# A change to a kernel

A Trainium2 kernel in Tile for eight cores. Each change is traced through the code before it is run; then its result is given, and at the end why.

## The inputs

From the reference program:

~~~python
D_MODEL = 2048
BATCH = 1
SEQ = 512
DEPTH = 1
RW_HEADS = 16
RW_HEAD = 64
RW_DIM = RW_HEADS * RW_HEAD
DECAY_LORA = 96
ICLR_LORA = 96
GATE_LORA = 256
GN_EPS = 64e-5
ATT_HEADS = 16
ATT_KV_HEADS = 4
ATT_GROUP = ATT_HEADS // ATT_KV_HEADS
ATT_HEAD = 64
ATT_Q_DIM = ATT_HEADS * ATT_HEAD
ATT_KV_DIM = ATT_KV_HEADS * ATT_HEAD
WINDOW = 128
BLOCK = 128
D_FF = 5632
CONV_W = 3
RMS_EPS = 1e-6
NEG_BIG = -1e30
RW_SHIFT_COLS = 3 * RW_DIM + DECAY_LORA + ICLR_LORA + GATE_LORA
ATT_COLS = ATT_Q_DIM + 2 * ATT_KV_DIM
GATE_COLS = 2 * D_MODEL
IN_COLS = RW_SHIFT_COLS + ATT_COLS + GATE_COLS
kernel_name = "hybrid_rwkv7_swa_gated_convffn"
_drawn_inputs = setup_float32
def setup_float32(seed: int = 0) -> dict:
    key = jax.random.key(0)
    ks = jax.random.split(key, 26)
    f32 = jnp.float32
    L = DEPTH
    nrm = lambda k, shape, s: jax.random.normal(k, shape, f32) * s
    return {
        "x": nrm(ks[0], (BATCH, SEQ, D_MODEL), 1.0),
        "norm1_g": 1.0 + nrm(ks[1], (L, D_MODEL), 0.02),
        "w_in": nrm(ks[2], (L, D_MODEL, IN_COLS), D_MODEL ** -0.5),
        "rw_mu": jax.random.uniform(ks[3], (L, RW_SHIFT_COLS), f32),
        "rw_w0": jax.random.uniform(ks[4], (L, RW_DIM), f32, -6.0, -1.0),
        "rw_w2": nrm(ks[5], (L, DECAY_LORA, RW_DIM), 0.1 * DECAY_LORA ** -0.5),
        "rw_a0": nrm(ks[6], (L, RW_DIM), 0.5),
        "rw_a2": nrm(ks[7], (L, ICLR_LORA, RW_DIM), ICLR_LORA ** -0.5),
        "rw_g2": nrm(ks[8], (L, GATE_LORA, RW_DIM), GATE_LORA ** -0.5),
        "rw_k_k": 0.85 + nrm(ks[9], (L, RW_DIM), 0.02),
        "rw_k_a": 1.0 + nrm(ks[10], (L, RW_DIM), 0.02),
        "rw_r_k": nrm(ks[11], (L, RW_HEADS, RW_HEAD), 0.1),
        "rw_gn_w": 1.0 + nrm(ks[12], (L, RW_DIM), 0.02),
        "rw_gn_b": nrm(ks[13], (L, RW_DIM), 0.02),
        "q_norm_g": 1.0 + nrm(ks[14], (L, ATT_HEAD), 0.02),
        "k_norm_g": 1.0 + nrm(ks[15], (L, ATT_HEAD), 0.02),
        "attn_sinks": nrm(ks[16], (L, ATT_HEADS), 0.5),
        "w_branch": nrm(ks[17], (L, RW_DIM + ATT_Q_DIM, D_MODEL), RW_DIM ** -0.5),
        "w_out": nrm(ks[18], (L, D_MODEL, D_MODEL), D_MODEL ** -0.5),
        "norm2_g": 1.0 + nrm(ks[19], (L, D_MODEL), 0.02),
        "w_up": nrm(ks[20], (L, D_MODEL, 2 * D_FF), D_MODEL ** -0.5),
        "conv_w": nrm(ks[21], (L, CONV_W, 2 * D_FF), CONV_W ** -0.5),
        "conv_b": nrm(ks[22], (L, 2 * D_FF), 0.02),
        "w_down": nrm(ks[23], (L, D_FF, D_MODEL), D_FF ** -0.5),
    }
def setup_float32(seed=0):
    import zlib
    import numpy as np
    out = dict(_drawn_inputs(seed))
    spreads = {}
    factors = {'norm1_g': 4.031,
     'rw_w2': 64.0,
     'rw_k_k': 200.0,
     'rw_k_a': 8.0,
     'rw_gn_w': 200.0,
     'rw_gn_b': 200.0,
     'q_norm_g': 200.0,
     'k_norm_g': 200.0,
     'attn_sinks': 31.4,
     'norm2_g': 32.272,
     'conv_b': 32.296}
    for name, (base, spread) in spreads.items():
        noise = np.random.default_rng([zlib.crc32(name.encode()), seed]).standard_normal(out[name].shape)
        drawn = base * np.exp(spread * noise) if base else spread * noise
        out[name] = __import__('jax').numpy.asarray(drawn.astype(out[name].dtype))
    for name, factor in factors.items():
        out[name] = (out[name] * factor).astype(out[name].dtype)
    return out
def setup_inputs():
    return {k: jnp.asarray(v).astype(jnp.bfloat16) for k, v in setup_float32(0).items()}
~~~

## The kernel

This version passes the check below. Parts that the changes do not touch are left out, as marked.

~~~python
import math
import numpy as np
import ml_dtypes
import concourse.bass as bass
from concourse import mybir
BF = mybir.dt.bfloat16
F32 = mybir.dt.float32
ALU = mybir.AluOpType
ACT = mybir.ActivationFunctionType
AX = mybir.AxisListType
G8 = [list(range(8))]
CORES = ("core_a", "core_b", "hbm")
NEG = -1e30
T = 512
HT = 256
LN_C = -0.5 * math.exp(-0.5)
def input_shard_spec():
    last2 = (None, CORES)
    last3 = (None, None, CORES)
    mid3 = (None, CORES, None)
    return {
        "w_branch": last3, "w_out": last3, "w_down": last3,
        "rw_w0": last2, "rw_a0": last2, "rw_k_k": last2, "rw_k_a": last2,
        "rw_gn_w": last2, "rw_gn_b": last2, "rw_r_k": mid3,
        "rw_w2": last3, "rw_a2": last3, "rw_g2": last3,
        "attn_sinks": last2, "norm2_g": last2,
    }
def _consts():
    p = np.arange(128)
    same = (p[:, None] // 64) == (p[None, :] // 64)
    eye = np.eye(128)
    strict_t = (same & (p[:, None] < p[None, :])).astype(float)
    incl_t = (same & (p[:, None] <= p[None, :])).astype(float)
    strict = strict_t.T
    blk = same.astype(float)
    cb = np.concatenate(
        [eye, strict_t, incl_t, strict_t, incl_t, strict, blk, blk / 64.0, eye - blk / 64.0, np.ones((128, 128)), blk[:, [0, 64]]],
        axis=1,
    ).astype(ml_dtypes.bfloat16)
    d = (128 + p[:, None] - np.arange(256)[None, :]).astype(np.float32)
    ok = (d >= 0) & (d < 128)
    slopes = np.exp2(-8.0 * np.arange(1, 17, dtype=np.float32) / 16).astype(np.float32)
    al = np.where(ok[None], -slopes[:, None, None] * d[None], np.float32(NEG)).astype(np.float32)
    al = al.reshape(8, 2, 128, 256).transpose(0, 2, 1, 3).reshape(8 * 128, 512).copy()
    return cb, al, eye.astype(np.float32)
def kernel(tc, ins, outs):
    nc = tc.nc
    V, S, P, TE, SY = nc.vector, nc.scalar, nc.gpsimd, nc.tensor, nc.sync
    pid = SY.partition_id()
    kvh = pid // 2
    cb_np, al_np, eye_np = _consts()
    cb_d = nc.inline_tensor(cb_np, name="constbf")
    al_d = nc.inline_tensor(al_np, name="alibi")
    ey_d = nc.inline_tensor(eye_np, name="eyef")
    win = ins["w_in"][0].rearrange("(k p) c -> p k c", p=128)
    wup = ins["w_up"][0].rearrange("(k p) c -> p k c", p=128)
    with (
        tc.sbuf_pool(name="keep", bufs=1) as kp,
        tc.psum_pool(name="mm", bufs=3) as pmm,
        tc.psum_pool(name="rw", bufs=5) as prw,
    ):
        bp_cm = tc.sbuf_pool(name="big", bufs=1)
        bp = bp_cm.__enter__()
        def big(shape, dt, name, kb):
            return bp.tile(list(shape), dt, name=name, tag=name, offset=int(kb * 1024))
        def mmt(shape=(128, 512), dt=F32):
            return pmm.tile(list(shape), dt, tag="mm", name="mmps")
        def rwt(shape=(128, 512), dt=F32):
            return prw.tile(list(shape), dt, tag="rw", name="rwps")
        cb = kp.tile([128, 10 * 128 + 2], BF, name="cb")
        cbs = lambda i, n=1: cb[:, i * 128:(i + n) * 128]
        ident, mask4, masklow, blk, blk64, center, ones, hsel = (
            cbs(0), cbs(1, 4), cbs(5), cbs(6), cbs(7), cbs(8), cbs(9), cb[:, 10 * 128:10 * 128 + 2])
        SY.dma_start(out=cb[:], in_=cb_d[:, :])
        eyef = kp.tile([128, 128], F32, name="eyef")
        va = kp.tile([32, 128], BF, name="va")
        SY.dma_start(out=va[0:16, :], in_=ins["norm1_g"][0].rearrange("(k p) -> k p", p=128))
        xs = big([128, 4, 2048], BF, "xs", 48)
        xr = ins["x"][0].rearrange("(t p) d -> p t d", p=128)
        SY.dma_start(out=xs[:, 0, :], in_=xr[:, 0, :])
        SY.dma_start(out=xs[:, 1, :], in_=xr[:, 1, :])
        w_l = big([128, 16, 56], BF, "w_l", 88)
        SY.dma_start(out=w_l[:], in_=win[:, :, bass.ds(pid * 56 + 3072, 56)])
        w_r = big([128, 16, 128], BF, "w_r", 94)
        w_k = big([128, 16, 128], BF, "w_k", 90)
        w_v = big([128, 16, 128], BF, "w_v", 98)
        w_q = big([128, 16, 128], BF, "w_q", 80)
        w_kv = big([128, 16, 128], BF, "w_kv", 84)
        SY.dma_start(out=eyef[:], in_=ey_d[:, :])
        SY.dma_start(out=va[16:17, :], in_=ins["rw_mu"][:, bass.ds(pid * 128, 128)])
        SY.dma_start(out=va[17:18, :], in_=ins["rw_mu"][:, bass.ds(pid * 128 + 1024, 128)])
        SY.dma_start(out=va[18:19, :], in_=ins["rw_mu"][:, bass.ds(pid * 128 + 2048, 128)])
        for i, n in enumerate(["rw_w0", "rw_a0", "rw_k_k", "rw_k_a", "rw_gn_w", "rw_gn_b"]):
            SY.dma_start(out=va[19 + i:20 + i, :], in_=ins[n][:, :])
        SY.dma_start(out=va[25:26, :], in_=ins["rw_r_k"].rearrange("a h d -> a (h d)"))
        SY.dma_start(out=va[26:28, :], in_=ins["norm2_g"][0].rearrange("(k p) -> k p", p=128))
        for j in range(2):
            SY.dma_start(out=va[28:29, j * 64:j * 64 + 64], in_=ins["q_norm_g"][:, :])
            SY.dma_start(out=va[29:30, j * 64:j * 64 + 64], in_=ins["k_norm_g"][:, :])
        SY.dma_start(out=va[30:31, 0:56], in_=ins["rw_mu"][:, bass.ds(pid * 56 + 3072, 56)])
        SY.dma_start(out=va[30:31, 56:128], in_=ins["norm1_g"][:, 0:72])
        SY.dma_start(out=va[31:32, :], in_=ins["norm1_g"][:, 0:128])
        SY.dma_start(out=w_k[:], in_=win[:, :, bass.ds(pid * 128 + 1024, 128)])
        SY.dma_start(out=xs[:, 2, :], in_=xr[:, 2, :])
        SY.dma_start(out=xs[:, 3, :], in_=xr[:, 3, :])
        SY.dma_start(out=w_r[:], in_=win[:, :, bass.ds(pid * 128, 128)])
        SY.dma_start(out=w_v[:], in_=win[:, :, bass.ds(pid * 128 + 2048, 128)])
        lw2 = kp.tile([56, 2, 128], BF, name="lw2")
        la2 = kp.tile([56, 3, 128], BF, name="la2")
        lg2 = kp.tile([56, 5, 128], BF, name="lg2")
        P.memset(la2[:], 0.0)
        P.memset(lg2[:], 0.0)
        w2, a2, g2 = ins["rw_w2"][0], ins["rw_a2"][0], ins["rw_g2"][0]
        SY.dma_start(out=lw2[:, 0, :], in_=w2[0:56, :])
        SY.dma_start(out=lw2[0:40, 1, :], in_=w2[56:96, :])
        SY.dma_start(out=la2[40:56, 0, :], in_=a2[0:16, :])
        SY.dma_start(out=la2[:, 1, :], in_=a2[16:72, :])
        SY.dma_start(out=la2[0:24, 2, :], in_=a2[72:96, :])
        SY.dma_start(out=lg2[24:56, 0, :], in_=g2[0:32, :])
        SY.dma_start(out=lg2[:, 1:5, :], in_=g2[32:256, :].rearrange("(j p) c -> p j c", p=56))
        SY.dma_start(out=w_q[:], in_=win[:, :, bass.ds(pid * 128 + 3520, 128)])
        SY.dma_start(out=w_kv[:, :, 0:64], in_=win[:, :, bass.ds(kvh * 64 + 4544, 64)])
        SY.dma_start(out=w_kv[:, :, 64:128], in_=win[:, :, bass.ds(kvh * 64 + 4800, 64)])
        alb = kp.tile([128, 2, 256], F32, name="alb")
        SY.dma_start(out=alb[:].rearrange("p a b -> p (a b)"), in_=al_d[bass.ds(pid * 128, 128), :])
        snk = kp.tile([128, 2], BF, name="snk")
        SY.dma_start(out=snk[:], in_=ins["attn_sinks"][0:1, :].broadcast_to([128, 2]))
        w_b = big([128, 16, 256], BF, "w_b", 24)
        w_o = big([128, 16, 256], BF, "w_o", 32)
        SY.dma_start(out=w_b[:], in_=ins["w_branch"][0].rearrange("(k p) c -> p k c", p=128))
        SY.dma_start(out=w_o[:], in_=ins["w_out"][0].rearrange("(k p) c -> p k c", p=128))
        xo = kp.tile([128, 4, 256], BF, name="xo")
        SY.dma_start(out=xo[:], in_=xr[:, :, bass.ds(pid * 256, 256)])
        vb = kp.tile([44, 128], BF, name="vb")
        cw, cbi = ins["conv_w"][0], ins["conv_b"][0]
        for j in range(3):
            for g in range(2):
                SY.dma_start(out=vb[j * 10 + g * 5:j * 10 + g * 5 + 5, :],
                             in_=cw[j, bass.ds(pid * 704 + g * 5632, 640)].rearrange("(m c) -> m c", c=128))
                SY.dma_start(out=vb[40 + j:41 + j, g * 64:g * 64 + 64],
                             in_=cw[j:j + 1, bass.ds(pid * 704 + g * 5632 + 640, 64)])
        for g in range(2):
            SY.dma_start(out=vb[30 + g * 5:35 + g * 5, :],
                         in_=cbi[bass.ds(pid * 704 + g * 5632, 640)].rearrange("(m c) -> m c", c=128))
            SY.dma_start(out=vb[43:44, g * 64:g * 64 + 64],
                         in_=ins["conv_b"][:, bass.ds(pid * 704 + g * 5632 + 640, 64)])
        w_u0 = big([128, 8, 2, 704], BF, "w_u0", 114)
        for q in range(2):
            for g in range(2):
                SY.dma_start(out=w_u0[:, 4 * q:4 * q + 4, g, :],
                             in_=wup[:, 4 * q:4 * q + 4, bass.ds(pid * 704 + g * 5632, 704)])
        vcol = kp.tile([128, 32], F32, name="vcol")
        vps = rwt((128, 32), BF)
        TE.transpose(vps[:], va[:], ident[0:32, 0:32])
        V.tensor_copy(vcol[:], vps[:])
        g1 = lambda k: vcol[:, k:k + 1]
        mu_r, mu_k, mu_v, w0, a0, k_k, k_a, gn_w, gn_b, r_k, = [vcol[:, 16 + i:17 + i] for i in range(10)]
        n2g = lambda a: vcol[:, 26 + a:27 + a]
        kgain = vcol[:, 29:30]
        mu_l = vcol[0:56, 30:31]
        vx = kp.tile([128, 12], F32, name="vx")
        V.tensor_scalar(vx[:, 0:3], vcol[:, 16:19], -1.0, 1.0, op0=ALU.mult, op1=ALU.add)
        V.tensor_scalar(vx[:, 3:4], vcol[:, 30:31], -1.0, 1.0, op0=ALU.mult, op1=ALU.add)
        V.tensor_scalar(vx[:, 4:6], vcol[:, 19:21], 0.5, None, op0=ALU.mult)
        V.tensor_scalar(vx[:, 6:7], k_a, -1.0, 1.0, op0=ALU.mult, op1=ALU.add)
        V.tensor_scalar(vx[:, 7:8], vcol[:, 28:29], 0.125, None, op0=ALU.mult)
        om_r, om_k, om_v = vx[:, 0:1], vx[:, 1:2], vx[:, 2:3]
        om_l = vx[0:56, 3:4]
        w0h, a0h, omka, qgain = vx[:, 4:5], vx[:, 5:6], vx[:, 6:7], vx[:, 7:8]
        rmask = kp.tile([128, HT], F32, name="rmask")
        P.memset(rmask[:], 1.0)
        P.memset(rmask[:].rearrange("p (c t) -> p c t", t=64)[:, :, 0:1], 0.0)
        hT = big([128, 16, T], BF, "hT", 64)
        rstd = kp.tile([128, T], F32, name="rstd")
        ssq = kp.tile([128, 4], F32, name="ssq")
        rs4 = kp.tile([128, 4], F32, name="rs4")
        junk = big([128, 2048], BF, "junk", 106)
        onesf = kp.tile([128, 128], F32, name="onesf")
        V.memset(onesf[:], 1.0)
        mhalf = kp.tile([128, 8], F32, name="mhalf")
        V.memset(mhalf[:], -0.5)
        def rsq_bcast(src, n, scale, add, name):
            s = kp.tile([128, 8], F32, name="rsq", tag="rsq", bufs=2)
            sv = s[:, 0:2 * n]
            V.tensor_scalar(sv, src, scale, add, op0=ALU.mult, op1=ALU.add)
            P.tensor_tensor(sv, sv, mhalf[:, 0:2 * n], op=ALU.pow)
            X = kp.tile([128, 2, 2, 128], F32, name="rsx", tag="rsx", bufs=1)
            w = 128 // min(n, 2)
            for i in range(0, n, 2):
                c = min(n, 2)
                V.tensor_copy(X[:, i // 2].rearrange("p j (d t) -> p j d t", t=w),
                              sv.rearrange("p (j n) -> p j n", n=n)[:, :, i:i + c].unsqueeze(3).to_broadcast([128, 2, c, w]))
            outp = []
            for i in range(0, n, 2):
                ps = rwt((128, 2, 128))
                for j in range(2):
                    TE.transpose(ps[:, j, :], X[:, i // 2, j, :], eyef[:])
                outp.append(ps[:].rearrange("p j t -> p (j t)"))
            return outp
        def xprep(h):
            for k4 in range(4):
                ps = rwt((128, 4, HT), BF)
                for kk in range(4):
                    for j in range(2):
                        TE.transpose(ps[:, kk, j * 128:(j + 1) * 128],
                                     xs[:, 2 * h + j, (4 * k4 + kk) * 128:(4 * k4 + kk + 1) * 128], ident)
                for kk in range(4):
                    k = 4 * k4 + kk
                    dst = hT[:, k, h * HT:(h + 1) * HT]
                    if kk % 2 == 0:
                        V.tensor_scalar(dst, ps[:, kk, :], g1(k), None, op0=ALU.mult)
                    else:
                        S.activation(dst, ps[:, kk, :], ACT.Copy, scale=g1(k))
            for j in range(2):
                t = 2 * h + j
                S.activation(junk[:], xs[:, t, :], ACT.Square, accum_out=ssq[:, t:t + 1])
            (ps,) = rsq_bcast(ssq[:, 2 * h:2 * h + 2], 1, 1.0 / 2048, 1e-6, "x")
            S.copy(rstd[:, h * HT:(h + 1) * HT], ps)
        def zmm(w, h, m=128, off=0):
            ps = mmt((128, HT))
            for k in range(16):
                TE.matmul(ps[0:m, :], w[:, k, off:off + m], hT[:, k, h * HT:(h + 1) * HT], start=k == 0, stop=k == 15)
            return ps
        zb = {}
        for n in "rkvl":
            zb[n] = kp.tile([128, 1 + HT], F32, name=f"zb_{n}")
            V.memset(zb[n][:, 0:1], 0.0)
        hs = lambda h: slice(h * HT, (h + 1) * HT)
        zshift = {n: [kp.tile([128, HT], F32 if n == "k" else BF, name=f"zs_{n}{h}") for h in range(2)] for n in "rkvl"}
        def zrw(n, w, h, mu, om, m=128):
            ps = zmm(w, h, m)
            z = zb[n]
            if h:
                V.tensor_copy(z[0:m, 0:1], z[0:m, HT:HT + 1])
            V.tensor_tensor(z[0:m, 1:1 + HT], ps[0:m, :], rstd[0:m, hs(h)], op=ALU.mult)
            t = kp.tile([128, HT], F32, name="zt", tag="zt", bufs=2)
            S.activation(t[0:m, :], z[0:m, 1:1 + HT], ACT.Copy, scale=om)
            V.scalar_tensor_tensor(zshift[n][h][0:m, :], z[0:m, 0:HT], mu, t[0:m, :], op0=ALU.mult, op1=ALU.add)
            return zshift[n][h]
        def gather(out, src, pat, stream):
            with tc.collective(replica_groups=G8, shared_outs=[out], sems=1, stream=stream) as cc:
                (recv,) = cc.sems
                inc = cc.remote_dma_broadcast_einops(out, src, remote_sem=recv, repeat=pat)
                cc.wait_inc(recv, inc, acquire=[out])
        lall = [big([56, 8, HT], BF, f"lall{h}", 4 * h) for h in range(2)]
        zr, zk, zv = {}, {}, {}
        for h in range(2):
            xprep(h)
            zl = zrw("l", w_l, h, mu_l, om_l, 56)
            gather(lall[h][:], zl[0:56, :], "R p f -> S p R f", "l")
            zk[h] = zrw("k", w_k, h, mu_k, om_k)
            zr[h] = zrw("r", w_r, h, mu_r, om_r)
            zv[h] = zrw("v", w_v, h, mu_v, om_v)
        w_g = big([128, 16, 512], BF, "w_g", 90)
        SY.dma_start(out=w_g[:, :, 0:256], in_=win[:, :, bass.ds(pid * 256 + 5056, 256)])
        SY.dma_start(out=w_g[:, :, 256:512], in_=win[:, :, bass.ds(pid * 256 + 7104, 256)])
        rp_cm = tc.sbuf_pool(name="rwkv", bufs=1)
        rp = rp_cm.__enter__()
        pb = kp.tile([128, 8, 65], F32, name="pb")
        V.memset(pb[:, :, 0:1], 1.0)
        MQ = kp.tile([128, 8, 2, 128], BF, name="MQ")
        P.memset(MQ[:], 0.0)
        Hs = [None] + [kp.tile([128, 128], BF, name=f"H{c}", tag="H", bufs=3) for c in range(1, 9)]
        omine = [kp.tile([128, 2, HT], BF, name=f"omine{h}") for h in range(2)]
        orw = [big([128, 8, HT], BF, f"orw{h}", 4 * h) for h in range(2)]
        oat = [big([128, 8, HT], BF, f"oat{h}", 8 + 4 * h) for h in range(2)]
        def rf(name, dt=F32, shape=(128, HT), bufs=1):
            return rp.tile(list(shape), dt, name=name, tag=name, bufs=bufs)
        def c4(ap):
            return ap.rearrange("p (c t) -> p c t", t=64)
        def rwkv(h):
# ... lines 272 to 274 left out
            sgt = big([56, 5, HT], F32, f"sgt{h}", 48)
            S.activation(sgt[:], la[:, 3:8, :], ACT.Tanh, scale=0.5)
            sg = big([56, 5, HT], BF, f"sg{h}", 44)
            V.tensor_scalar(sg[:], sgt[:], 0.5, 0.5, op0=ALU.mult, op1=ALU.add)
            wa = rwt((128, 2, HT))
            TE.matmul(wa[:, 0, :], lw2[:, 0, :], th[:, 0, :], start=True, stop=False)
            TE.matmul(wa[:, 0, :], lw2[0:40, 1, :], th[0:40, 1, :], start=False, stop=True)
            TE.matmul(wa[:, 1, :], la2[:, 0, :], la[:, 1, :], start=True, stop=False)
            TE.matmul(wa[:, 1, :], la2[:, 1, :], la[:, 2, :], start=False, stop=False)
            TE.matmul(wa[:, 1, :], la2[0:24, 2, :], la[0:24, 3, :], start=False, stop=True)
            tw = rf("kb")
            S.activation(tw[:], wa[:, 0, :], ACT.Tanh, scale=0.5, bias=w0h)
            ta = rf("rn")
            S.activation(ta[:], wa[:, 1, :], ACT.Tanh, scale=0.5, bias=a0h)
            lw = rf("lw")
            V.tensor_scalar(lw[:], tw[:], LN_C, LN_C, op0=ALU.mult, op1=ALU.add)
            a = rf("a")
            V.tensor_scalar(a[:], ta[:], 0.5, 0.5, op0=ALU.mult, op1=ALU.add)
            L = rf("L")
            V.tensor_tensor_scan(L[:], rmask[:], lw[:], 0.0, op0=ALU.mult, op1=ALU.add)
            pbh = pb[:, 4 * h:4 * h + 4, :]
            S.activation(pbh[:, :, 1:65], c4(L[:]), ACT.Exp)
            eN = rf("eN")
            S.activation(eN[:], L[:], ACT.Exp, scale=-1.0)
            Pc, Pp, Pt = pbh[:, :, 64:65], pbh[:, :, 0:64], pbh[:, :, 1:65]
            k, r, v = zk[h], zr[h], zv[h]
            sq = rf("sq", BF)
            S.activation(sq[:], k[:], ACT.Square, scale=k_k)
            ss = rwt((128, 2, 2))
            for j in range(2):
                TE.matmul(ss[:, j, :], sq[:, j * 128:(j + 1) * 128], hsel, start=True, stop=True)
            sm4 = rf("sm4", F32, (128, 4))
            V.tensor_scalar(sm4[:], ss[:].rearrange("p j d -> p (j d)"), 1e-24, None, op0=ALU.max)
            (rn,) = rsq_bcast(sm4[:], 2, 1.0, 0.0, "k")
            kkn = rf("kkn")
            V.scalar_tensor_tensor(kkn[:], k[:], k_k, rn, op0=ALU.mult, op1=ALU.mult)
            AR = big([128, 2, HT], BF, f"AR{h}", 46.5)
            V.scalar_tensor_tensor(c4(AR[:, 0, :]), c4(kkn[:]), -1.0, Pp, op0=ALU.mult, op1=ALU.mult)
# ... lines 313 to 315 left out
            BK = big([128, 2, HT], F32, f"BK{h}", 108)
# ... lines 317 to 346 left out
            TM = big([128, 2, 4, 128], BF, f"TM{h}", 106)
            V.tensor_copy(TM[:], tmp[:])
            AT = big([128, 4, 4, 128], BF, f"AT{h}", 53)
            N = [rf("N", BF, (128, 4, 128), bufs=2)] + [None] * 5
# ... lines 351 to 400 left out
            WZ = rf("WZ", BF, (128, 4, 2, 64))
# ... lines 402 to 464 left out
        vtm = rp.tile([128, 4, 64], BF, name="vtm")
        snkf = rp.tile([128, 2], F32, name="snkf")
        V.tensor_copy(snkf[:], snk[:])
        def att(h):
            ps = zmm(w_q, h)
            qz = big([128, HT], F32, f"qz{h}", 59)
# ... lines 471 to 498 left out
            for u in range(4):
# ... lines 500 to 502 left out
                rows = slice(hd * 64, hd * 64 + 64)
                ps = rwt((128, 256))
                TE.matmul(ps[:, lo:256], qn[rows, j * 128:(j + 1) * 128], kn[rows, n * 128 - 128 + lo:(n + 1) * 128], start=True, stop=True)
                V.tensor_tensor(sc[:, u, lo:], ps[:, lo:], alb[:, hd, lo:], op=ALU.add)
                V.reduce_max(mx[:, u:u + 1], sc[:, u, lo:], axis=AX.X)
            mxa = rf("mxa", F32, (128, 2, 2))
            V.tensor_tensor(mxa[:], mx[:].rearrange("p (j d) -> p j d", d=2), snkf[:].unsqueeze(1).to_broadcast([128, 2, 2]), op=ALU.max)
            nm = rf("nm", F32, (128, 4))
            V.tensor_scalar(nm[:], mxa[:].rearrange("p j d -> p (j d)"), -1.0, None, op0=ALU.mult)
            es = rf("es", F32, (128, 2, 2))
            V.tensor_tensor(es[:], snkf[:].unsqueeze(1).to_broadcast([128, 2, 2]), mxa[:], op=ALU.subtract)
            S.activation(es[:], es[:], ACT.Exp)
            for u in range(4):
                n = 2 * h + u // 2
                lo = 0 if n else 128
                S.activation(pr[:, u, lo:], sc[:, u, lo:], ACT.Exp, bias=nm[:, u:u + 1], accum_out=den[:, u:u + 1])
            V.tensor_tensor(den[:], den[:], es[:].rearrange("p j d -> p (j d)"), op=ALU.add)
            V.reciprocal(den[:], den[:])
            for u in range(4):
                n = 2 * h + u // 2
                lo = 0 if n else 128
                V.tensor_scalar(pr[:, u, lo:], pr[:, u, lo:], den[:, u:u + 1], None, op0=ALU.mult)
                for b in range(2):
                    if n or b:
                        TE.transpose(pT_ps[:, u, b, :], pr[:, u, b * 128:(b + 1) * 128], ident)
            if h:
                S.copy(pT[:], pT_ps[:])
            else:
                S.copy(pT[:, 0:2, 1, :], pT_ps[:, 0:2, 1, :])
                S.copy(pT[:, 2:4], pT_ps[:, 2:4])
            op = rwt((128, 2, 128))
            for u in range(4):
                j, hd = u // 2, u % 2
# ... lines 536 to 542 left out
        for h in range(2):
            att(h)
        gts = [big([128, 4, HT], BF, f"gts{h}", 40 + 2 * h) for h in range(2)]
        for h in range(2):
            for m in range(4):
                ps = zmm(w_g, h, 128, m * 128)
                gz = kp.tile([128, HT], F32, name="gz", tag="zt", bufs=2)
                V.tensor_tensor(gz[:], ps[:], rstd[:, hs(h)], op=ALU.mult)
                S.activation(gz[:], gz[:], ACT.Tanh, scale=0.5)
                P.tensor_scalar(gts[h][:, m, :], gz[:], 0.5, 0.5, op0=ALU.mult, op1=ALU.add)
        rp_cm.__exit__(None, None, None)
        w_u1 = big([128, 8, 2, 704], BF, "w_u1", 64)
        for q in range(2):
            for g in range(2):
                SY.dma_start(out=w_u1[:, 4 * q:4 * q + 4, g, :],
                             in_=wup[:, 8 + 4 * q:12 + 4 * q, bass.ds(pid * 704 + g * 5632, 704)])
        w_uk = lambda k: (w_u0 if k < 8 else w_u1)[:, k % 8]
        w_mix = big([128, 16, 2, 64], BF, "w_mix", 86)
        P.tensor_copy(w_mix[:, 0:8], w_u0[:, :, :, 640:704])
        P.tensor_copy(w_mix[:, 8:16], w_u1[:, :, :, 640:704])
        w_d = big([128, 8, 6, 256], BF, "w_d", 90)
        wdr = ins["w_down"][0].rearrange("(r q) c -> q r c", r=8)
        for i in range(5):
            SY.dma_start(out=w_d[:, :, i, :], in_=wdr[i * 128:(i + 1) * 128])
        SY.dma_start(out=w_d[0:64, :, 5, :], in_=wdr[640:704])
        fp_cm = tc.sbuf_pool(name="ffn", bufs=1, reuse_waits="tile")
        fp = fp_cm.__enter__()
        ymine = [kp.tile([128, 2, HT], BF, name=f"ymine{h}") for h in range(2)]
        yall = []
        hmine = [kp.tile([128, 2, HT], BF, name=f"hmine{h}") for h in range(2)]
        hall = []
        x1T = [kp.tile([128, 2, HT], BF, name=f"x1T{h}") for h in range(2)]
        rstd2 = [kp.tile([128, HT], F32, name=f"rstd2_{h}") for h in range(2)]
        def branch(h):
            for m in range(2):
                acc = []
                for b, src in ((1, oat[h]), (0, orw[h])):
                    ps = mmt((128, HT))
                    for k in range(8):
                        TE.matmul(ps[:], w_b[:, b * 8 + k, m * 128:(m + 1) * 128], src[:, k, :], start=k == 0, stop=k == 7)
                    t = kp.tile([128, HT], F32, name="bt", tag="bt", bufs=2)
                    V.tensor_tensor(t[:], gts[h][:, 2 * b + m, :], ps[:], op=ALU.mult)
                    acc.append(t)
                V.tensor_tensor(ymine[h][:, m, :], acc[0][:], acc[1][:], op=ALU.add)
            yall.append(big([128, 8, 2, HT], BF, f"yall{h}", 16))
            gather(yall[h][:], ymine[h][:], "R p a f -> S p R a f", f"o{h}")
        def outp(h):
            sqx = kp.tile([128, 2, HT], BF, name="sqx", tag="sqx", bufs=1)
            for m in range(2):
                ps = mmt((128, HT))
                for k in range(16):
                    TE.matmul(ps[:], w_o[:, k, m * 128:(m + 1) * 128], yall[h][:, k // 2, k % 2, :], start=k == 0, stop=k == 15)
                    if k == 0:
                        for j in range(2):
                            TE.matmul(ps[:, j * 128:(j + 1) * 128], xo[:, 2 * h + j, m * 128:(m + 1) * 128], ident,
                                      start=False, stop=False)
                V.tensor_scalar(hmine[h][:, m, :], ps[:], n2g(m), None, op0=ALU.mult)
                S.activation(sqx[:, m, :], ps[:], ACT.Square)
                S.copy(x1T[h][:, m, :], ps[:])
            hall.append(big([128, 8, 2, HT], BF, f"hall{h}", 48 + 8 * h))
            gather(hall[h][:], hmine[h][:], "R p a f -> S p R a f", f"o{h}")
            sp = rwt((128, 2))
            for j in range(2):
                for m in range(2):
                    TE.matmul(sp[:, j:j + 1], sqx[:, m, j * 128:(j + 1) * 128], ones[:, 0:1], start=m == 0, stop=m == 1)
            sm = kp.tile([128, 2], F32, name="sm", tag="sm", bufs=2)
            V.tensor_copy(sm[:], sp[:])
            sall = kp.tile([128, 8, 2], F32, name="sall", tag="sall", bufs=2)
            gather(sall[:], sm[:], "R p f -> S p R f", f"s{h}")
            ssum = kp.tile([128, 2], F32, name="ssum", tag="ssum", bufs=2)
# ... lines 613 to 618 left out
        vcb = fp.tile([128, 44], F32, name="vcb")
        vps2 = rwt((128, 44), BF)
        TE.transpose(vps2[:], vb[:], ident[0:44, 0:44])
        V.tensor_copy(vcb[:], vps2[:])
        def cvec(j, m):
            if m == 10:
                c = 40 + j
            else:
                c = j * 10 + m
            return vcb[:, c:c + 1]
        halo = fp.tile([128, 11, 2], BF, name="halo")
        fmine = [fp.tile([128, 6, HT], BF, name=f"fmine{h}") for h in range(2)]
        fall = [big([128, 8, 5, HT], BF, f"fall{h}", 24 * h) for h in range(2)]
        frem = [big([64, 8, HT], BF, f"frem{h}", 24 * h + 20) for h in range(2)]
        def conv(m, h):
            ps = mmt((128, HT))
            for k in range(16):
                kr, ka = k // 2, k % 2
                rhs = hall[h][:, kr, ka, :]
                if m < 10:
                    TE.matmul(ps[:], w_uk(k)[:, m // 5, (m % 5) * 128:(m % 5 + 1) * 128], rhs, start=k == 0, stop=k == 15)
                else:
                    TE.matmul(ps[:], w_mix[:, k, :, :].rearrange("p g c -> p (g c)"), rhs, start=k == 0, stop=k == 15)
            u = fp.tile([128, 2 + HT], BF, name="u", tag="u", bufs=6)
            if h:
                V.tensor_copy(u[:, 0:2], halo[:, m, :])
            else:
                V.memset(u[:, 0:2], 0.0)
            V.tensor_tensor(u[:, 2:], ps[:], rstd2[h][:], op=ALU.mult)
            if h == 0:
                V.tensor_copy(halo[:, m, :], u[:, HT:])
            c = fp.tile([128, HT], BF, name="cv", tag="cv", bufs=4)
            c2 = fp.tile([128, HT], F32, name="cv2", tag="cv2", bufs=4)
            S.activation(c2[:], u[:, 2:], ACT.Identity, scale=cvec(2, m), bias=cvec(3, m))
            V.scalar_tensor_tensor(c2[:], u[:, 1:1 + HT], cvec(1, m), c2[:], op0=ALU.mult, op1=ALU.add)
            V.scalar_tensor_tensor(c[:], u[:, 0:HT], cvec(0, m), c2[:], op0=ALU.mult, op1=ALU.add)
            return c
        def up(h):
            for i in range(6):
                if i < 5:
                    cv = conv(i, h)
                    cg = conv(5 + i, h)
                    s = fp.tile([128, HT], BF, name="sl", tag="sl", bufs=2)
                    S.activation(s[:], cg[:], ACT.Silu)
                    V.tensor_tensor(fmine[h][:, i, :], s[:], cv[:], op=ALU.mult)
                else:
                    c = conv(10, h)
                    s = fp.tile([128, HT], BF, name="sl", tag="sl", bufs=2)
                    S.activation(s[0:64, :], c[64:128, :], ACT.Silu)
                    V.tensor_tensor(fmine[h][0:64, 5, :], s[0:64, :], c[0:64, :], op=ALU.mult)
# ... lines 669 to 678 left out
        def down(h):
            for j in range(2):
                t = 2 * h + j
                ts = slice(j * 128, (j + 1) * 128)
                ps = rwt((128, 256))
                for a in range(2):
                    TE.matmul(ps[:, a * 128:(a + 1) * 128], x1T[h][:, a, ts], ident, start=a == 0, stop=False, skip_group_check=True)
                for i in range(5):
                    for r in range(8):
# ... lines 688 to 690 left out
                om = fp.tile([128, 256], BF, name="om", tag="om", bufs=4)
# ... lines 692 to 695 left out
        for h in range(2):
            down(h)
        fp_cm.__exit__(None, None, None)
        bp_cm.__exit__(None, None, None)
~~~

## The check

Each version is built for the chip and then run in the instruction-level simulator with its race detector on. The run must end, and the outputs must be finite and agree with the reference within bounds. A version can fail by a data race, a semaphore race, a deadlock, NaN or inf, wrong values, a read of memory that it has not written, or a refusal by the build. The simulator fills memory that was never written with NaN and refuses most reads of bytes that still belong to an earlier tile. Tile gives a tile its slot at its first write; tiles of one tag take their slots in the order in which the code first writes them, while other ready work may be reordered; a deadlock over slots is found when the kernel is built.

## Change 1, to the kernel above

~~~diff
--- before.py
+++ after.py
@@ -58,6 +58,7 @@
         tc.sbuf_pool(name="keep", bufs=1) as kp,
         tc.psum_pool(name="mm", bufs=3) as pmm,
         tc.psum_pool(name="rw", bufs=5) as prw,
+        tc.manual_schedule(engines={mybir.EngineType.SP}),
     ):
         bp_cm = tc.sbuf_pool(name="big", bufs=1)
         bp = bp_cm.__enter__()
@@ -69,104 +70,96 @@
             return prw.tile(list(shape), dt, tag="rw", name="rwps")
         cb = kp.tile([128, 10 * 128 + 2], BF, name="cb")
         cbs = lambda i, n=1: cb[:, i * 128:(i + n) * 128]
-        ident, mask4, masklow, blk, blk64, center, ones, hsel = (
-            cbs(0), cbs(1, 4), cbs(5), cbs(6), cbs(7), cbs(8), cbs(9), cb[:, 10 * 128:10 * 128 + 2])
-        SY.dma_start(out=cb[:], in_=cb_d[:, :])
+        ident_t = kp.tile([128, 128], BF, name="ident")
+        ident = ident_t[:]
+        mask4, masklow, blk, blk64, center, ones, hsel = (
+            cbs(1, 4), cbs(5), cbs(6), cbs(7), cbs(8), cbs(9), cb[:, 10 * 128:10 * 128 + 2])
         eyef = kp.tile([128, 128], F32, name="eyef")
-        va = kp.tile([32, 128], BF, name="va")
-        SY.dma_start(out=va[0:16, :], in_=ins["norm1_g"][0].rearrange("(k p) -> k p", p=128))
+        vg = kp.tile([16, 128], BF, name="vg")
+        va = kp.tile([16, 128], BF, name="va")
+        V.memset(va[:], 0.0)
         xs = big([128, 4, 2048], BF, "xs", 48)
         xr = ins["x"][0].rearrange("(t p) d -> p t d", p=128)
-        SY.dma_start(out=xs[:, 0, :], in_=xr[:, 0, :])
-        SY.dma_start(out=xs[:, 1, :], in_=xr[:, 1, :])
         w_l = big([128, 16, 56], BF, "w_l", 88)
-        SY.dma_start(out=w_l[:], in_=win[:, :, bass.ds(pid * 56 + 3072, 56)])
         w_r = big([128, 16, 128], BF, "w_r", 94)
         w_k = big([128, 16, 128], BF, "w_k", 90)
         w_v = big([128, 16, 128], BF, "w_v", 98)
         w_q = big([128, 16, 128], BF, "w_q", 80)
         w_kv = big([128, 16, 128], BF, "w_kv", 84)
-        SY.dma_start(out=eyef[:], in_=ey_d[:, :])
-        SY.dma_start(out=va[16:17, :], in_=ins["rw_mu"][:, bass.ds(pid * 128, 128)])
-        SY.dma_start(out=va[17:18, :], in_=ins["rw_mu"][:, bass.ds(pid * 128 + 1024, 128)])
-        SY.dma_start(out=va[18:19, :], in_=ins["rw_mu"][:, bass.ds(pid * 128 + 2048, 128)])
-        for i, n in enumerate(["rw_w0", "rw_a0", "rw_k_k", "rw_k_a", "rw_gn_w", "rw_gn_b"]):
-            SY.dma_start(out=va[19 + i:20 + i, :], in_=ins[n][:, :])
-        SY.dma_start(out=va[25:26, :], in_=ins["rw_r_k"].rearrange("a h d -> a (h d)"))
-        SY.dma_start(out=va[26:28, :], in_=ins["norm2_g"][0].rearrange("(k p) -> k p", p=128))
-        for j in range(2):
-            SY.dma_start(out=va[28:29, j * 64:j * 64 + 64], in_=ins["q_norm_g"][:, :])
-            SY.dma_start(out=va[29:30, j * 64:j * 64 + 64], in_=ins["k_norm_g"][:, :])
-        SY.dma_start(out=va[30:31, 0:56], in_=ins["rw_mu"][:, bass.ds(pid * 56 + 3072, 56)])
-        SY.dma_start(out=va[30:31, 56:128], in_=ins["norm1_g"][:, 0:72])
-        SY.dma_start(out=va[31:32, :], in_=ins["norm1_g"][:, 0:128])
-        SY.dma_start(out=w_k[:], in_=win[:, :, bass.ds(pid * 128 + 1024, 128)])
-        SY.dma_start(out=xs[:, 2, :], in_=xr[:, 2, :])
-        SY.dma_start(out=xs[:, 3, :], in_=xr[:, 3, :])
-        SY.dma_start(out=w_r[:], in_=win[:, :, bass.ds(pid * 128, 128)])
-        SY.dma_start(out=w_v[:], in_=win[:, :, bass.ds(pid * 128 + 2048, 128)])
         lw2 = kp.tile([56, 2, 128], BF, name="lw2")
         la2 = kp.tile([56, 3, 128], BF, name="la2")
         lg2 = kp.tile([56, 5, 128], BF, name="lg2")
-        P.memset(la2[:], 0.0)
-        P.memset(lg2[:], 0.0)
+        V.memset(la2[:], 0.0)
+        V.memset(lg2[:], 0.0)
         w2, a2, g2 = ins["rw_w2"][0], ins["rw_a2"][0], ins["rw_g2"][0]
+        alb = kp.tile([128, 2, 256], F32, name="alb")
+        snk = kp.tile([128, 2], BF, name="snk")
+        xo = kp.tile([128, 4, 256], BF, name="xo")
+        vb = kp.tile([44, 128], BF, name="vb")
+        w_b = big([128, 16, 256], BF, "w_b", 24)
+        w_o = big([128, 16, 256], BF, "w_o", 32)
+        w_u0 = big([128, 8, 2, 704], BF, "w_u0", 114)
+        SY.dma_start(out=ident, in_=cb_d[:, 0:128])
+        SY.dma_start(out=vg[:], in_=ins["norm1_g"][0].rearrange("(k p) -> k p", p=128))
+        SY.dma_start(out=xs[:, 0, :], in_=xr[:, 0, :])
+        SY.dma_start(out=xs[:, 1, :], in_=xr[:, 1, :])
+        SY.dma_start(out=w_l[:], in_=win[:, :, bass.ds(pid * 56 + 3072, 56)])
+        SY.dma_start(out=eyef[:], in_=ey_d[:, :])
+        SY.dma_start(out=va[0:3, :],
+                     in_=ins["rw_mu"][0, 0:3072].rearrange("(j c) -> j c", c=1024)[:, bass.ds(pid * 128, 128)])
+        SY.dma_start(out=va[14:15, 0:56], in_=ins["rw_mu"][:, bass.ds(pid * 56 + 3072, 56)])
+        SY.dma_start(out=w_k[:], in_=win[:, :, bass.ds(pid * 128 + 1024, 128)])
+        for i, n in enumerate(["rw_w0", "rw_a0", "rw_k_k", "rw_k_a"]):
+            SY.dma_start(out=va[3 + i:4 + i, :], in_=ins[n][:, :])
+        SY.dma_start(out=w_r[:], in_=win[:, :, bass.ds(pid * 128, 128)])
+        for i, n in enumerate(["rw_gn_w", "rw_gn_b"]):
+            SY.dma_start(out=va[7 + i:8 + i, :], in_=ins[n][:, :])
+        SY.dma_start(out=va[9:10, :], in_=ins["rw_r_k"].rearrange("a h d -> a (h d)"))
+        SY.dma_start(out=va[10:12, :], in_=ins["norm2_g"][0].rearrange("(k p) -> k p", p=128))
+        SY.dma_start(out=w_v[:], in_=win[:, :, bass.ds(pid * 128 + 2048, 128)])
+        for j in range(2):
+            SY.dma_start(out=va[12:13, j * 64:j * 64 + 64], in_=ins["q_norm_g"][:, :])
+            SY.dma_start(out=va[13:14, j * 64:j * 64 + 64], in_=ins["k_norm_g"][:, :])
+        SY.dma_start(out=xs[:, 2, :], in_=xr[:, 2, :])
+        SY.dma_start(out=xs[:, 3, :], in_=xr[:, 3, :])
+        SY.dma_start(out=cb[:, 128:], in_=cb_d[:, 128:])
         SY.dma_start(out=lw2[:, 0, :], in_=w2[0:56, :])
         SY.dma_start(out=lw2[0:40, 1, :], in_=w2[56:96, :])
         SY.dma_start(out=la2[40:56, 0, :], in_=a2[0:16, :])
         SY.dma_start(out=la2[:, 1, :], in_=a2[16:72, :])
         SY.dma_start(out=la2[0:24, 2, :], in_=a2[72:96, :])
+        SY.dma_start(out=w_q[:], in_=win[:, :, bass.ds(pid * 128 + 3520, 128)])
         SY.dma_start(out=lg2[24:56, 0, :], in_=g2[0:32, :])
         SY.dma_start(out=lg2[:, 1:5, :], in_=g2[32:256, :].rearrange("(j p) c -> p j c", p=56))
-        SY.dma_start(out=w_q[:], in_=win[:, :, bass.ds(pid * 128 + 3520, 128)])
         SY.dma_start(out=w_kv[:, :, 0:64], in_=win[:, :, bass.ds(kvh * 64 + 4544, 64)])
         SY.dma_start(out=w_kv[:, :, 64:128], in_=win[:, :, bass.ds(kvh * 64 + 4800, 64)])
-        alb = kp.tile([128, 2, 256], F32, name="alb")
         SY.dma_start(out=alb[:].rearrange("p a b -> p (a b)"), in_=al_d[bass.ds(pid * 128, 128), :])
-        snk = kp.tile([128, 2], BF, name="snk")
         SY.dma_start(out=snk[:], in_=ins["attn_sinks"][0:1, :].broadcast_to([128, 2]))
-        w_b = big([128, 16, 256], BF, "w_b", 24)
-        w_o = big([128, 16, 256], BF, "w_o", 32)
-        SY.dma_start(out=w_b[:], in_=ins["w_branch"][0].rearrange("(k p) c -> p k c", p=128))
-        SY.dma_start(out=w_o[:], in_=ins["w_out"][0].rearrange("(k p) c -> p k c", p=128))
-        xo = kp.tile([128, 4, 256], BF, name="xo")
         SY.dma_start(out=xo[:], in_=xr[:, :, bass.ds(pid * 256, 256)])
-        vb = kp.tile([44, 128], BF, name="vb")
         cw, cbi = ins["conv_w"][0], ins["conv_b"][0]
-        for j in range(3):
+        def late_loads():
+            SY.dma_start(out=w_b[:], in_=ins["w_branch"][0].rearrange("(k p) c -> p k c", p=128))
+            SY.dma_start(out=w_o[:], in_=ins["w_out"][0].rearrange("(k p) c -> p k c", p=128))
+            for q in range(2):
+                for g in range(2):
+                    SY.dma_start(out=w_u0[:, 4 * q:4 * q + 4, g, :],
+                                 in_=wup[:, 4 * q:4 * q + 4, bass.ds(pid * 704 + g * 5632, 704)])
+            for j in range(3):
+                for g in range(2):
+                    SY.dma_start(out=vb[j * 10 + g * 5:j * 10 + g * 5 + 5, :],
+                                 in_=cw[j, bass.ds(pid * 704 + g * 5632, 640)].rearrange("(m c) -> m c", c=128))
+                    SY.dma_start(out=vb[40 + j:41 + j, g * 64:g * 64 + 64],
+                                 in_=cw[j:j + 1, bass.ds(pid * 704 + g * 5632 + 640, 64)])
             for g in range(2):
-                SY.dma_start(out=vb[j * 10 + g * 5:j * 10 + g * 5 + 5, :],
-                             in_=cw[j, bass.ds(pid * 704 + g * 5632, 640)].rearrange("(m c) -> m c", c=128))
-                SY.dma_start(out=vb[40 + j:41 + j, g * 64:g * 64 + 64],
-                             in_=cw[j:j + 1, bass.ds(pid * 704 + g * 5632 + 640, 64)])
-        for g in range(2):
-            SY.dma_start(out=vb[30 + g * 5:35 + g * 5, :],
-                         in_=cbi[bass.ds(pid * 704 + g * 5632, 640)].rearrange("(m c) -> m c", c=128))
-            SY.dma_start(out=vb[43:44, g * 64:g * 64 + 64],
-                         in_=ins["conv_b"][:, bass.ds(pid * 704 + g * 5632 + 640, 64)])
-        w_u0 = big([128, 8, 2, 704], BF, "w_u0", 114)
-        for q in range(2):
-            for g in range(2):
-                SY.dma_start(out=w_u0[:, 4 * q:4 * q + 4, g, :],
-                             in_=wup[:, 4 * q:4 * q + 4, bass.ds(pid * 704 + g * 5632, 704)])
+                SY.dma_start(out=vb[30 + g * 5:35 + g * 5, :],
+                             in_=cbi[bass.ds(pid * 704 + g * 5632, 640)].rearrange("(m c) -> m c", c=128))
+                SY.dma_start(out=vb[43:44, g * 64:g * 64 + 64],
+                             in_=ins["conv_b"][:, bass.ds(pid * 704 + g * 5632 + 640, 64)])
         vcol = kp.tile([128, 32], F32, name="vcol")
-        vps = rwt((128, 32), BF)
-        TE.transpose(vps[:], va[:], ident[0:32, 0:32])
-        V.tensor_copy(vcol[:], vps[:])
+        vgp = rwt((128, 16), BF)
+        TE.transpose(vgp[:], vg[:], ident[0:16, 0:16])
+        V.tensor_copy(vcol[:, 0:16], vgp[:])
         g1 = lambda k: vcol[:, k:k + 1]
-        mu_r, mu_k, mu_v, w0, a0, k_k, k_a, gn_w, gn_b, r_k, = [vcol[:, 16 + i:17 + i] for i in range(10)]
-        n2g = lambda a: vcol[:, 26 + a:27 + a]
-        kgain = vcol[:, 29:30]
-        mu_l = vcol[0:56, 30:31]
-        vx = kp.tile([128, 12], F32, name="vx")
-        V.tensor_scalar(vx[:, 0:3], vcol[:, 16:19], -1.0, 1.0, op0=ALU.mult, op1=ALU.add)
-        V.tensor_scalar(vx[:, 3:4], vcol[:, 30:31], -1.0, 1.0, op0=ALU.mult, op1=ALU.add)
-        V.tensor_scalar(vx[:, 4:6], vcol[:, 19:21], 0.5, None, op0=ALU.mult)
-        V.tensor_scalar(vx[:, 6:7], k_a, -1.0, 1.0, op0=ALU.mult, op1=ALU.add)
-        V.tensor_scalar(vx[:, 7:8], vcol[:, 28:29], 0.125, None, op0=ALU.mult)
-        om_r, om_k, om_v = vx[:, 0:1], vx[:, 1:2], vx[:, 2:3]
-        om_l = vx[0:56, 3:4]
-        w0h, a0h, omka, qgain = vx[:, 4:5], vx[:, 5:6], vx[:, 6:7], vx[:, 7:8]
         rmask = kp.tile([128, HT], F32, name="rmask")
         P.memset(rmask[:], 1.0)
         P.memset(rmask[:].rearrange("p (c t) -> p c t", t=64)[:, :, 0:1], 0.0)
@@ -179,6 +172,8 @@
         V.memset(onesf[:], 1.0)
         mhalf = kp.tile([128, 8], F32, name="mhalf")
         V.memset(mhalf[:], -0.5)
+        half = kp.tile([128, 1], F32, name="half")
+        V.memset(half[:], 0.5)
         def rsq_bcast(src, n, scale, add, name):
             s = kp.tile([128, 8], F32, name="rsq", tag="rsq", bufs=2)
             sv = s[:, 0:2 * n]
@@ -216,6 +211,23 @@
                 S.activation(junk[:], xs[:, t, :], ACT.Square, accum_out=ssq[:, t:t + 1])
             (ps,) = rsq_bcast(ssq[:, 2 * h:2 * h + 2], 1, 1.0 / 2048, 1e-6, "x")
             S.copy(rstd[:, h * HT:(h + 1) * HT], ps)
+        xprep(0)
+        mu_r, mu_k, mu_v, w0, a0, k_k, k_a, gn_w, gn_b, r_k, = [vcol[:, 16 + i:17 + i] for i in range(10)]
+        n2g = lambda a: vcol[:, 26 + a:27 + a]
+        kgain = vcol[:, 29:30]
+        mu_l = vcol[0:56, 30:31]
+        vps = rwt((128, 15), BF)
+        TE.transpose(vps[:], va[0:15, :], ident[0:15, 0:15])
+        V.tensor_copy(vcol[:, 16:31], vps[:])
+        vx = kp.tile([128, 12], F32, name="vx")
+        V.tensor_scalar(vx[:, 0:3], vcol[:, 16:19], -1.0, 1.0, op0=ALU.mult, op1=ALU.add)
+        V.tensor_scalar(vx[:, 3:4], vcol[:, 30:31], -1.0, 1.0, op0=ALU.mult, op1=ALU.add)
+        V.tensor_scalar(vx[:, 4:6], vcol[:, 19:21], 0.5, None, op0=ALU.mult)
+        V.tensor_scalar(vx[:, 6:7], k_a, -1.0, 1.0, op0=ALU.mult, op1=ALU.add)
+        V.tensor_scalar(vx[:, 7:8], vcol[:, 28:29], 0.125, None, op0=ALU.mult)
+        om_r, om_k, om_v = vx[:, 0:1], vx[:, 1:2], vx[:, 2:3]
+        om_l = vx[0:56, 3:4]
+        w0h, a0h, omka, qgain = vx[:, 4:5], vx[:, 5:6], vx[:, 6:7], vx[:, 7:8]
         def zmm(w, h, m=128, off=0):
             ps = mmt((128, HT))
             for k in range(16):
@@ -245,7 +257,8 @@
         lall = [big([56, 8, HT], BF, f"lall{h}", 4 * h) for h in range(2)]
         zr, zk, zv = {}, {}, {}
         for h in range(2):
-            xprep(h)
+            if h:
+                xprep(h)
             zl = zrw("l", w_l, h, mu_l, om_l, 56)
             gather(lall[h][:], zl[0:56, :], "R p f -> S p R f", "l")
             zk[h] = zrw("k", w_k, h, mu_k, om_k)
@@ -254,6 +267,7 @@
         w_g = big([128, 16, 512], BF, "w_g", 90)
         SY.dma_start(out=w_g[:, :, 0:256], in_=win[:, :, bass.ds(pid * 256 + 5056, 256)])
         SY.dma_start(out=w_g[:, :, 256:512], in_=win[:, :, bass.ds(pid * 256 + 7104, 256)])
+        late_loads()
         rp_cm = tc.sbuf_pool(name="rwkv", bufs=1)
         rp = rp_cm.__enter__()
         pb = kp.tile([128, 8, 65], F32, name="pb")
@@ -549,7 +563,7 @@
                 gz = kp.tile([128, HT], F32, name="gz", tag="zt", bufs=2)
                 V.tensor_tensor(gz[:], ps[:], rstd[:, hs(h)], op=ALU.mult)
                 S.activation(gz[:], gz[:], ACT.Tanh, scale=0.5)
-                P.tensor_scalar(gts[h][:, m, :], gz[:], 0.5, 0.5, op0=ALU.mult, op1=ALU.add)
+                S.activation(gts[h][:, m, :], gz[:], ACT.Identity, scale=0.5, bias=half[:, 0:1])
         rp_cm.__exit__(None, None, None)
         w_u1 = big([128, 8, 2, 704], BF, "w_u1", 64)
         for q in range(2):
@@ -558,8 +572,6 @@
                              in_=wup[:, 8 + 4 * q:12 + 4 * q, bass.ds(pid * 704 + g * 5632, 704)])
         w_uk = lambda k: (w_u0 if k < 8 else w_u1)[:, k % 8]
         w_mix = big([128, 16, 2, 64], BF, "w_mix", 86)
-        P.tensor_copy(w_mix[:, 0:8], w_u0[:, :, :, 640:704])
-        P.tensor_copy(w_mix[:, 8:16], w_u1[:, :, :, 640:704])
         w_d = big([128, 8, 6, 256], BF, "w_d", 90)
         wdr = ins["w_down"][0].rearrange("(r q) c -> q r c", r=8)
         for i in range(5):
@@ -662,6 +674,9 @@
                     S.activation(s[:], cg[:], ACT.Silu)
                     V.tensor_tensor(fmine[h][:, i, :], s[:], cv[:], op=ALU.mult)
                 else:
+                    if h == 0:
+                        V.tensor_copy(w_mix[:, 0:8], w_u0[:, :, :, 640:704])
+                        V.tensor_copy(w_mix[:, 8:16], w_u1[:, :, :, 640:704])
                     c = conv(10, h)
                     s = fp.tile([128, HT], BF, name="sl", tag="sl", bufs=2)
                     S.activation(s[0:64, :], c[64:128, :], ACT.Silu)
~~~

### Trace

1. Hunks in order.
 - `tc.manual_schedule(engines={mybir.EngineType.SP})` joins the `with`.
 - The load block: `ident` gets its own tile `ident_t`; `va` shrinks to 16 rows and `vg` is new; memsets of `la2`, `lg2` go from P to V; SP loads are reordered; `w_b`, `w_o`, `w_u0`, `vb` loads go into `late_loads()`.
 - `vcol` is filled by two transposes, with two `rw` PSUM tiles `vgp` and `vps`.
 - `half` [128,1] F32 is new.
 - `xprep(0)` moves above the second transpose and `vx`; the loop calls `xprep` only for h=1.
 - `late_loads()` runs after the `w_g` loads.
 - The `gts` affine goes from P to S.
 - The `w_mix` copies go from P before `w_d` to V inside `up(0)`, i=5.

2. The vector columns. Could a row land under a wrong name? Old rows 16..30 become `va` rows 0..14, and `V.tensor_copy(vcol[:, 16:31], vps[:])` adds 16 back. Rows: 0-2 mu, 3-6 w0,a0,k_k,k_a, 7-8 gn, 9 r_k, 10-11 norm2, 12 q, 13 k, 14 mu_l. Columns: 16-18, 19-22, 23-24, 25, 26-27, 28, 29, 30. These match `vcol[:, 16 + i:17 + i]`, `26 + a`, `28:29`, `29:30` and `30:31`. The merged mu load takes [3,1024] and slices `pid * 128`, which gives flat offsets pid*128, +1024 and +2048, as before.

3. Unwritten bytes in `va`. Row 14 receives only columns 0:56 by DMA. `V.memset(va[:], 0.0)` is written earlier in code, covers all 16 rows, and overlaps each later DMA, so Tile orders them. Hence `vx[:, 3:4]`, which reads all 128 partitions of column 30, sees zeros below partition 55. Column 31 of `vcol` is no longer written; the printed readers stop at column 30.

4. The odd transpose. `TE.transpose(vps[:], va[0:15, :], ident[0:15, 0:15])` writes 15 bf16 elements per partition. The Trainium skill's PSUM page says a 2-byte transpose writes pairs, and an odd count zeroes the half-word after the last element. Pairs (0,1) to (12,13) are aligned and element 14 is in its low half, so elements 0..14 land properly. The zero goes to element 15, bytes 30-31. PSUM tiles are padded to a bank and the `rw` tag takes its largest tile, so no other live tile sits there; the copy reads only 15. No stated rule makes 15 columns illegal. `vgp` has 16 columns, an even count.

5. The constants. `cb[:, 128:]` now comes from `cb_d[:, 128:]`, 1154 columns each, and `cb[:, 0:128]` is never written. Printed names taken from `cb` start at `cbs(1, 4)`, column 128, and run to `hsel` at 1280:1282. `ident` is loaded from `cb_d[:, 0:128]`, the eye block. Left-out lines can be expected to use these names, but they are not shown.

6. `xprep(0)` earlier. It reads `xs[:, 0:2]`, `ident`, `g1(k)` from columns 0:16, `eyef`, `mhalf` and `ssq`. The writes come before it: SP loads, `V.tensor_copy(vcol[:, 0:16], vgp[:])`, and the `mhalf` memset. `rsq_bcast`, `hT`, `rstd`, `junk` are all defined above the call. For h=1, `xprep(1)` reads `xs[:, 2:4]`, loaded as well.

7. `rw` slots. Order is vgp, four xprep tiles, the rsq tile, then `vps`: seven first writes over five slots. The rsq tile takes the slot of `vgp`, freed by its copy; `vps` takes the first xprep slot, freed by the V and S evacuations. None of those readers needs `vps` or `vx`, so no cycle appears.

8. SP in fixed order. Could a load at the head wait for something behind it? For data, the early loads wait at most on V memsets of `va`, `la2`, `lg2`, which wait on nothing. `w_g` occupies 90-106 KB and waits for readers of `w_k` (90-94), `w_r` (94-98) and `w_v` (98-102), that is for the h=1 `zmm` calls. Those need `xs`, `ident`, `vg`, `va` and the weights, all ahead of `w_g` on SP. `late_loads()` follows; its consumers `branch`, `outp`, `conv` and `vps2` are written later. `w_u1` (64-86) waits for `hT`, `w_q`, `w_kv`, whose readers need only loads ahead of it. `w_d` (90-114) waits for `w_g` and the rwkv tiles at 106-110. Each wait points backwards in code order, so the fixed queue costs time only. Which engine issues the gathers is not printed; their calls also stand in the same order on all eight cores.

9. Space of late tiles. `w_b` at 24-32, `w_o` at 32-40, `w_u0` at 114-136 KB. Among printed tiles, `lall` 0-8, `oat` 8-16, `yall` 16-24 and `gts` 40-44 avoid them; `fall` and `frem` reuse 0-48 only in the FFN, after `outp`. Unprinted tiles in `rwkv` and `att` lived beside these loaded weights in the passing version, whose contents had to survive until `branch` and `conv`, so an overlap there would already have kept that version from passing.

10. `late_loads()` contents. `cw`, `cbi` are bound before the function; `vb` rows 0-29, 30-39, 40-42 and 43 are all covered over both halves, and `TE.transpose(vps2[:], vb[:], ...)` comes after. `w_u0` is filled with q=0,1 and g=0,1, k rows 0-3 and 4-7.

11. `w_mix`. First trips of `up(0)`, i=0..4, use `conv(0..9, 0)`, whose m<10 branch reads `w_uk` alone. At i=5 the two V copies write k 0:8 and 8:16 and then `conv(10, 0)` reads `w_mix[:, k]`. For h=1 the bytes stay. The call order of `up` is left out, but `halo` is written only in h=0 and read in h=1, which demands `up(0)` first. `w_mix` holds 16*2*64*2 = 4096 bytes, 86-90 KB; `w_u1` ends at 86 and `w_d` starts at 90, so the later first write collides with neither. Its older overlaps `w_kv` and `w_l` have finished readers that Tile tracks. The copy is bf16 SBUF to SBUF in three free dimensions, fit for V.

12. `gts`. `S.activation(... ACT.Identity, scale=0.5, bias=half[:, 0:1])` gives 0.5*z+0.5 as before; the bias is a written [128,1] F32 operand, legal for ScalarE. The bf16 output is in SBUF.

13. Growth of `keep`: ident 256, vg 256 and half 4 bytes per partition before padding, while `va` keeps 256; small against the pools. The total cannot be formed because `rwkv` is partly left out.

14. Weighing. No printed line gives a lost write, a cycle or a wrong column. The riskiest new access is the 15-column transpose, closed by `V.tensor_copy(vcol[:, 16:31], vps[:])`, which reads just the defined elements. The remaining doubts are the builder's handling of that odd width and of the manual SP order. The forecast is a pass.

Verdict before the run: it passes the check (chance of passing: 80 in 100).

### Result

The version passed the check.

## Why change 1 passed

A near version produced NaN or inf:

~~~text
concourse.bass_interp.WorkerFailure: Worker process crashed during simulation: 1 (exit code 1), 2 (exit code 1), 3 (exit code 1), 4 (exit code 1), 5 (exit code 1), 6 (exit code 1), 7 (exit code 1), 8 (exit code 1)
Worker 1 raised bass_rust.NonfiniteError: rwps_254 has 72 nan elements, 3.75%
(The other workers' errors are in this exception's `raised`, and on stderr.)
~~~

From that version to this one:

~~~diff
--- before.py
+++ after.py
@@ -78,4 +78,5 @@
         vg = kp.tile([16, 128], BF, name="vg")
         va = kp.tile([16, 128], BF, name="va")
+        V.memset(va[:], 0.0)
         xs = big([128, 4, 2048], BF, "xs", 48)
         xr = ins["x"][0].rearrange("(t p) d -> p t d", p=128)
~~~

The easiest place to break is row 14 of `va`. Its only DMA fills columns `0:56`, yet `TE.transpose(vps[:], va[0:15, :], ident[0:15, 0:15])` reads all 128 columns. `V.memset(va[:], 0.0)` covers all 16 rows and stands ahead of every load into `va`; Tile orders the overlapping writes, so columns 56 to 127 stay zero.

The near version lacks only that memset. Its message, "72 nan elements, 3.75%", fits this: 128 - 56 = 72 unwritten elements, and the transposed tile has 128 * 15 = 1920, of which 72 is 3.75%. The message gives only `rwps_254`, a tile made by `rwt`; of the printed `rwt` tiles `vps` alone has 128 * 15 elements, and it alone is written from `va`. The rule that unwritten memory holds NaN comes from the check's description.

The kernel before the change was protected by filler: `va[30:31, 56:128]` and `va[31:32, :]` were loaded from `norm1_g`. The change removes both loads, the memset replaces the first, and row 15 is outside the transpose.

The printed users, `mu_l` and `om_l`, take partitions `0:56`, so zeros elsewhere cannot alter a value. What the near version would do on a chip was not run.

The trace in hindsight. The forecast was right. Step 3 decided it: it names the part of row 14 without a DMA and the memset that closes it. It traces those bytes only to `vx[:, 3:4]`; the transpose reads them first. Its "zeros below partition 55" is loose: the zeros are in partitions 56 to 127.

Step 14 weighs the transpose for its odd width alone, and there its word on the copy holds: it reads only elements 0 to 14. The copy does not guard against row 14, though: column 30 comes from that row, and only the memset defines its columns 56 to 127, as the near run shows.

The pass settles, for the check, the odd width, the SP order and the space left open in step 13. Steps 9 and 11 leaned on left-out lines, for unprinted tiles and the order of `up`; step 8 left the gathers' issuing engine open.

To carry over. When rows packed for a transpose lose filler loads, compare the columns each row's DMAs write with the full width the transpose reads, and find the line that writes the rest first.
